# A change to a kernel

A Trainium2 kernel in Tile for eight cores. Each change is traced through the code before it is run; then its result is given, and at the end why.

## The inputs

From the reference program:

~~~python
D_MODEL = 2048
BATCH = 1
SEQ = 512
DEPTH = 1
CHUNK = 64
Q_BLOCK = 128
SB_HEADS = 8
SB_HEAD_DIM = 128
SB_WIDTH = SB_HEADS * SB_HEAD_DIM
SGU_GROUPS = 8
SGU_GROUP_DIM = 128
SGU_WIDTH = SGU_GROUPS * SGU_GROUP_DIM
SGU_LEN = 128
D_FF = 4 * D_MODEL
IN_COLS = 3 * SB_WIDTH + 2 * SGU_WIDTH + 2 * D_MODEL
EPS = 1e-6
kernel_name = "hybrid_stickbreak_sgu_block"
_drawn_inputs = setup_float32
def setup_float32(seed: int = 0) -> dict:
    key = jax.random.key(0)
    ks = jax.random.split(key, 16)
    f32 = jnp.float32
    nrm = lambda k, shape, s: jax.random.normal(k, shape, f32) * s
    return {
        "x": nrm(ks[0], (BATCH, SEQ, D_MODEL), 1.0),
        "g_mix": 1.0 + nrm(ks[1], (DEPTH, D_MODEL), 0.05),
        "w_in": nrm(ks[2], (DEPTH, D_MODEL, IN_COLS), D_MODEL ** -0.5),
        "g_q": 1.0 + nrm(ks[3], (DEPTH, SB_HEADS, SB_HEAD_DIM), 0.05),
        "g_k": 1.0 + nrm(ks[4], (DEPTH, SB_HEADS, SB_HEAD_DIM), 0.05),
        "sgu_ln_g": 1.0 + nrm(ks[5], (DEPTH, SGU_WIDTH), 0.05),
        "sgu_ln_b": nrm(ks[6], (DEPTH, SGU_WIDTH), 0.02),
        "w_spatial": nrm(ks[7], (DEPTH, SGU_GROUPS, SGU_LEN, SGU_LEN), SGU_LEN ** -0.5),
        "b_spatial": 1.0 + nrm(ks[8], (DEPTH, SGU_GROUPS, SGU_LEN), 0.05),
        "w_oa": nrm(ks[9], (DEPTH, SB_WIDTH, D_MODEL), SB_WIDTH ** -0.5),
        "w_ob": nrm(ks[10], (DEPTH, SGU_WIDTH, D_MODEL), SGU_WIDTH ** -0.5),
        "w_out": nrm(ks[11], (DEPTH, D_MODEL, D_MODEL), D_MODEL ** -0.5),
        "g_ff": 1.0 + nrm(ks[12], (DEPTH, D_MODEL), 0.05),
        "w_ff1": nrm(ks[13], (DEPTH, D_MODEL, D_FF), D_MODEL ** -0.5),
        "w_ff2": nrm(ks[14], (DEPTH, D_FF, D_MODEL), D_FF ** -0.5),
    }
def setup_float32(seed=0):
    import zlib
    import numpy as np
    out = dict(_drawn_inputs(seed))
    spreads = {}
    factors = {'g_q': 7.947, 'g_k': 7.617, 'sgu_ln_g': 3.799, 'sgu_ln_b': 8.0, 'b_spatial': 3.626}
    for name, (base, spread) in spreads.items():
        noise = np.random.default_rng([zlib.crc32(name.encode()), seed]).standard_normal(out[name].shape)
        drawn = base * np.exp(spread * noise) if base else spread * noise
        out[name] = __import__('jax').numpy.asarray(drawn.astype(out[name].dtype))
    for name, factor in factors.items():
        out[name] = (out[name] * factor).astype(out[name].dtype)
    return out
def setup_inputs():
    return {k: jnp.asarray(v).astype(jnp.bfloat16) for k, v in setup_float32(0).items()}
~~~

## The kernel

This version passes the check below.

~~~python
import concourse.bass as bass
from concourse import mybir
BF = mybir.dt.bfloat16
F32 = mybir.dt.float32
ALU = mybir.AluOpType
ACT = mybir.ActivationFunctionType
CORES = ("core_a", "core_b", "hbm")
GROUPS = [list(range(8))]
EPS = 1e-6
NEG = -30000.0
def input_shard_spec():
    return {
        "g_q": (None, CORES, None),
        "g_k": (None, CORES, None),
        "sgu_ln_g": (None, CORES),
        "sgu_ln_b": (None, CORES),
        "w_spatial": (None, CORES, None, None),
        "b_spatial": (None, CORES, None),
        "w_oa": (None, None, CORES),
        "w_ob": (None, None, CORES),
        "w_out": (None, None, CORES),
        "g_ff": (None, CORES),
        "w_ff1": (None, None, CORES),
        "w_ff2": (None, None, CORES),
    }
def kernel(tc, ins, outs):
    nc = tc.nc
    PE, V, S, G, SP = nc.tensor, nc.vector, nc.scalar, nc.gpsimd, nc.sync
    out = outs[0]
    x = ins["x"]
    ET = mybir.EngineType
    DEP = mybir.DependencyInfo(mybir.DependencyClass.Sync, mybir.DependencyReason.DATA)
    with (
        tc.sbuf_pool(name="const", bufs=1) as cp,
        tc.sbuf_pool(name="acts", bufs=1) as ap_,
        tc.sbuf_pool(name="tmp", bufs=4) as tp,
        tc.psum_pool(name="mm", bufs=4) as mmp,
        tc.psum_pool(name="zz", bufs=2) as zzp,
        tc.psum_pool(name="sm", bufs=2) as smp,
        tc.manual_schedule(engines={ET.PE, ET.Activation, ET.DVE, ET.SP}),
    ):
        last = {}
        T = {}
        waiting = []
        def defer(n, fn):
            waiting.append([n, fn])
        def MM(*a, **k):
            last["pe"] = PE.matmul(*a, **k)
            for w in waiting:
                w[0] -= 1
            while waiting and waiting[0][0] <= 0:
                waiting.pop(0)[1]()
        def TR(*a):
            last["pe"] = PE.transpose(*a)
        def mm(dt=F32, shape=None):
            return mmp.tile(shape or [128, 512], dt, name="mm", tag="mm")
        def sm(shape, dt=F32):
            return smp.tile(shape, dt, name="sm", tag="sm")
        def A(i, shape, name):
            return ap_.tile(shape, BF, name=name, tag=f"A{i}")
        x_sb = [A(i, [128, 2, 2048], f"x_sb{i}") for i in range(2)]
        for tb in range(2):
            SP.dma_start(out=x_sb[tb // 2][:, tb % 2, :], in_=x[0, tb * 128:(tb + 1) * 128, :])
        pid = SP.partition_id()
        w_in = ins["w_in"]
        def load_win(tile, c0, col, n):
            for kh in range(2):
                SP.dma_start(
                    out=tile[:, kh * 8:(kh + 1) * 8, c0:c0 + n],
                    in_=w_in[0, kh * 1024:(kh + 1) * 1024, bass.ds(pid * n + col, n)].rearrange("(k p) c -> p k c", p=128),
                )
        stag = cp.tile([128, 128], BF, name="stag")
        stag2 = cp.tile([128, 128], BF, name="stag2")
        V.memset(stag[:], 0.0)
        S.dma_start(out=stag[0:16, :], in_=ins["g_mix"][0, :].rearrange("(k p) -> k p", p=128))
        S.preload_act_table_set("gelu_and_others")
        onesf = cp.tile([128, 128], F32, name="onesf")
        V.memset(onesf[:], 1.0)
        identf = cp.tile([128, 128], F32, name="identf")
        G.affine_select(out=identf[:], in_=onesf[:], compare_op=ALU.is_equal, fill=0.0, base=0, pattern=[[-1, 128]], channel_multiplier=1)
        ident = cp.tile([128, 128], BF, name="ident")
        V.tensor_copy(ident[:], identf[:])
        mhalf = cp.tile([128, 4], F32, name="mhalf")
        V.memset(mhalf[:], -0.5)
        V.memset(stag2[:], 0.0)
        w_ga = A(4, [128, 16, 256], "w_ga")
        w_vv = A(5, [128, 16, 256], "w_vv")
        w_qk = A(6, [128, 16, 256], "w_qk")
        w_gb = A(7, [128, 16, 256], "w_gb")
        w_u = ap_.tile([128, 16, 128], BF, name="w_u", tag="G0")
        load_win(w_ga, 0, 5120, 256)
        for tb in range(2, 4):
            SP.dma_start(out=x_sb[tb // 2][:, tb % 2, :], in_=x[0, tb * 128:(tb + 1) * 128, :])
        load_win(w_qk, 0, 0, 128)
        load_win(w_qk, 128, 1024, 128)
        G.dma_start(out=stag2[0:1, :], in_=ins["g_q"][0, :, :])
        G.dma_start(out=stag2[1:2, :], in_=ins["g_k"][0, :, :])
        G.dma_start(out=stag2[2:3, :], in_=ins["sgu_ln_g"][:, :])
        G.dma_start(out=stag2[3:5, :], in_=ins["g_ff"][0, :].rearrange("(k p) -> k p", p=128))
        wsp = cp.tile([128, 128], BF, name="wsp")
        G.dma_start(out=wsp[:], in_=ins["w_spatial"][0, 0, :, :])
        rows = cp.tile([1, 2, 128], BF, name="rows")
        G.dma_start(out=rows[:, 0, :], in_=ins["sgu_ln_b"][:, :])
        G.dma_start(out=rows[:, 1, :], in_=ins["b_spatial"][0, :, :])
        load_win(w_vv, 0, 2048, 128)
        load_win(w_vv, 128, 4096, 128)
        load_win(w_u, 0, 3072, 128)
        load_win(w_gb, 0, 7168, 256)
        xo = ap_.tile([128, 4, 256], BF, name="xo")
        SP.dma_start(out=xo[:], in_=x[0, :, bass.ds(pid * 256, 256)].rearrange("(t p) c -> p t c", p=128))
        w_ab = ap_.tile([128, 2, 8, 256], BF, name="w_ab", tag="w_ab")
        w_ob, w_oa = w_ab[:, 0], w_ab[:, 1]
        w1 = [ap_.tile([128, 16, 256], BF, name=f"w1_{i}") for i in range(4)]
        w2 = [ap_.tile([128, 8, 2, 256], BF, name="w2_0")]
        queue = []
        def later(dst, src):
            queue.append((dst, src))
        def halves(tile, src, n):
            r = src.rearrange("(k p) c -> p k c", p=128)
            for kh in range(2):
                later(tile[:, kh * n:(kh + 1) * n, :], r[:, kh * n:(kh + 1) * n, :])
        later(w_ob, ins["w_ob"][0].rearrange("(k p) c -> p k c", p=128))
        later(w_oa, ins["w_oa"][0].rearrange("(k p) c -> p k c", p=128))
        def later_wo():
            T["w_o"] = ap_.tile([128, 16, 256], BF, name="w_o", tag="w_o")
            halves(T["w_o"], ins["w_out"][0], 8)
        for i in range(4):
            halves(w1[i], ins["w_ff1"][0, :, i * 256:(i + 1) * 256], 8)
        def later_w2(i):
            for j in range(2):
                later(w2[i][:, :, j, :], ins["w_ff2"][0].rearrange("(r f j p) c -> p f j r c", r=8, f=4, j=2, p=128)[:, i, j])
        later_w2(0)
        def pace(n=1):
            for _ in range(n):
                if queue:
                    dst, src = queue.pop(0)
                    d = SP.dma_start(out=dst, in_=src)
                    tc.add_manual_dep(d.ins, last["pe"].ins.name, DEP, reason="pace the weight loads")
        pc = cp.tile([128, 16], F32, name="pc")
        pc2 = cp.tile([128, 8], F32, name="pc2")
        gq = cp.tile([128, 1], F32, name="gq")
        trif = cp.tile([128, 128], F32, name="trif")
        tri = cp.tile([128, 128], BF, name="tri")
        mneg = cp.tile([128, 256], BF, name="mneg")
        nones = cp.tile([128, 128], BF, name="nones")
        epsc = cp.tile([128, 1], F32, name="epsc")
        nident = cp.tile([128, 128], BF, name="nident")
        onesm = cp.tile([128, 128], BF, name="onesm")
        ones1 = cp.tile([128, 1], BF, name="ones1")
        gk, lng, gff = pc2[:, 1:2], pc2[:, 2:3], pc2[:, 3:5]
        G.affine_select(out=trif[:], in_=onesf[:], compare_op=ALU.is_ge, fill=0.0, base=0, pattern=[[-1, 128]], channel_multiplier=1)
        def first_consts():
            ps = sm([128, 128], BF)
            TR(ps[:], stag[:], ident[:])
            V.tensor_copy(pc[:], ps[:, 0:16])
        def more_consts():
            V.tensor_scalar(tri[:], trif[:], -1.0, None, ALU.mult)
            V.memset(mneg[:, 128:256], 0.0)
            V.tensor_scalar(mneg[:, 0:128], trif[:], NEG, None, ALU.mult)
            V.memset(nones[:], -1.0)
            V.tensor_scalar(nident[:], identf[:], -1.0, None, ALU.mult)
            V.memset(epsc[:], EPS)
            V.memset(onesm[:], 1.0 / 128.0)
            V.memset(ones1[:], 1.0)
        xT = [A(2 + h, [128, 16, 256], f"xT{h}") for h in range(2)]
        ssq = cp.tile([128, 4], F32, name="ssq")
        r = cp.tile([128, 4], F32, name="r")
        rT = cp.tile([128, 512], F32, name="rT")
        def prep(tb):
            t = slice((tb % 2) * 128, (tb % 2) * 128 + 128)
            xs = x_sb[tb // 2][:, tb % 2, :]
            for kq in range(2):
                pt = mm(BF, [128, 8, 128])
                for k in range(8):
                    kk = kq * 8 + k
                    TR(pt[:, k, :], xs[:, kk * 128:(kk + 1) * 128], ident[:])
                nv = 3 if kq else 8
                V.tensor_tensor(
                    xT[tb // 2][:, kq * 8:kq * 8 + nv, t], pt[:, 0:nv],
                    pc[:, kq * 8:kq * 8 + nv].unsqueeze(2).to_broadcast([128, nv, 128]), ALU.mult)
                for k in range(nv, 8):
                    kk = kq * 8 + k
                    S.mul(xT[tb // 2][:, kk, t], pt[:, k, :], pc[:, kk:kk + 1])
        junk = ap_.tile([128, 2, 2048], BF, name="junk", tag="w_o")
        def squares(tb, eng):
            xs = x_sb[tb // 2][:, tb % 2, :]
            if eng is S:
                S.activation(junk[:, 0], xs, ACT.Square, accum_out=ssq[:, tb:tb + 1])
            else:
                V.scalar_tensor_tensor(junk[:, 1], xs, 1.0, xs, ALU.mult, ALU.mult, accum_out=ssq[:, tb:tb + 1])
        def stat(h):
            t = slice(2 * h, 2 * h + 2)
            V.tensor_scalar(r[:, t], ssq[:, t], 1.0 / 2048.0, EPS, ALU.mult, ALU.add)
            G.tensor_tensor(r[:, t], r[:, t], mhalf[:, 0:2], ALU.pow)
        rd = [cp.tile([128, 2, 128], F32, name=f"rd{h}") for h in range(2)]
        def rdiag(h):
            for b in range(2):
                V.tensor_scalar(rd[h][:, b], identf[:], r[:, 2 * h + b:2 * h + b + 1], None, ALU.mult)
        def rbc(h):
            ps = sm([128, 256])
            MM(ps[:], onesf[:], rd[h][:].rearrange("p a b -> p (a b)"), start=True, stop=True)
            V.tensor_copy(rT[:, hs(h)], ps[:])
        def hs(h):
            return slice(h * 256, h * 256 + 256)
        def rTb(h):
            return rT[:, hs(h)].unsqueeze(1).to_broadcast([128, 2, 256])
        def proj(ps, w, h, m):
            for k in range(16):
                MM(ps, w[:, k, m * 128:(m + 1) * 128], xT[h][:, k, :], start=(k == 0), stop=(k == 15))
        tga = ap_.tile([128, 2, 2, 256], F32, name="tga")
        tgb = ap_.tile([128, 2, 2, 256], F32, name="tgb")
        def gate_evac(ps, tg, h):
            V.tensor_tensor(tg[:, h], ps[:], rTb(h), ALU.mult)
        def gate_tanh(tg, h):
            S.activation(tg[:, h], tg[:, h], ACT.Tanh, scale=0.5)
        v_sb = ap_.tile([128, 4, 128], BF, name="v_sb")
        vg = ap_.tile([128, 4, 128], F32, name="vg")
        st = cp.tile([128, 4, 2], F32, name="st")
        def vv(tb):
            ps = mm(F32, [128, 256])
            for k in range(16):
                MM(ps[:], xT[tb // 2][:, k, (tb % 2) * 128:(tb % 2) * 128 + 128], w_vv[:, k, :], start=(k == 0), stop=(k == 15))
            S.mul(vg[:, tb, :], ps[:, 128:256], r[:, tb:tb + 1])
            V.tensor_scalar(v_sb[:, tb, :], ps[:, 0:128], r[:, tb:tb + 1], None, ALU.mult)
        def vgelu():
            for tb in range(4):
                S.activation(vg[:, tb, :], vg[:, tb, :], ACT.Gelu, accum_out=st[:, tb, 0:1])
                jk = tp.tile([128, 128], F32, name="jk", tag="jk", bufs=2)
                V.scalar_tensor_tensor(jk[:], vg[:, tb, :], 1.0, vg[:, tb, :], ALU.mult, ALU.mult, accum_out=st[:, tb, 1:2])
        st_all = cp.tile([128, 8, 8], F32, name="st_all")
        st4 = cp.tile([128, 4, 8], F32, name="st4")
        mom = cp.tile([128, 4, 2], F32, name="mom")
        rstd = cp.tile([128, 4], F32, name="rstd")
        vn = ap_.tile([128, 4, 128], BF, name="vn")
        cur = {}
        def open_group(outs_, n):
            cur["cm"] = tc.collective(replica_groups=GROUPS, shared_outs=outs_, sems=n)
            cur["cc"] = cur["cm"].__enter__()
            cur["i"] = 0
        def close_group():
            cur["cm"].__exit__(None, None, None)
        def allgather(dst, src):
            cc, i = cur["cc"], cur["i"]
            cur["i"] += 1
            cc.remote_dma_broadcast_einops(dst, src, remote_sem=cc.sems[i], repeat="R p f -> S p R f")
            cc.wait_inc(cc.sems[i], 16, acquire=[dst])
        def ln_exchange():
            allgather(st_all[:], st[:].rearrange("p a b -> p (a b)"))
        def ln_stats():
            V.tensor_tensor(st4[:], st_all[:, 0:4, :], st_all[:, 4:8, :], ALU.add)
            V.tensor_tensor(st4[:, 0:2, :], st4[:, 0:2, :], st4[:, 2:4, :], ALU.add)
            V.tensor_tensor(mom[:].rearrange("p a b -> p (a b)"), st4[:, 0, :], st4[:, 1, :], ALU.add)
            V.tensor_scalar(mom[:], mom[:], 1.0 / 1024.0, None, ALU.mult)
            V.tensor_tensor(rstd[:], mom[:, :, 0], mom[:, :, 0], ALU.mult)
            V.tensor_tensor(rstd[:], mom[:, :, 1], rstd[:], ALU.subtract)
            V.tensor_scalar(rstd[:], rstd[:], 0.0, EPS, ALU.max, ALU.add)
            G.tensor_tensor(rstd[:], rstd[:], mhalf[:], ALU.pow)
        def ln_apply():
            for tb in range(4):
                V.tensor_scalar(vn[:, tb, :], vg[:, tb, :], mom[:, tb, 0:1], rstd[:, tb:tb + 1], ALU.subtract, ALU.mult)
        wT = cp.tile([128, 128], BF, name="wT")
        bias2 = cp.tile([128, 128], F32, name="bias2")
        def spatial_consts():
            ps = sm([128, 128], BF)
            TR(ps[:], stag2[:], ident[:])
            V.tensor_copy(pc2[:], ps[:, 0:8])
            V.tensor_scalar(gq[:], pc2[:, 0:1], 128.0 ** -0.5, None, ALU.mult)
            ps = sm([128, 128], BF)
            TR(ps[:], wsp[:], ident[:])
            V.tensor_copy(wT[:], ps[:])
            V.memset(wT[64:128, 0:64], 0.0)
        rowsf = cp.tile([1, 3, 128], F32, name="rowsf")
        def spatial_consts2():
            V.tensor_copy(rowsf[:, 0:2, :], rows[:])
            ps = sm([1, 128])
            MM(ps[:], ones1[:], wT[:], start=True, stop=True)
            V.tensor_copy(rowsf[:, 2, :], ps[:])
        def spatial_consts3():
            ps = sm([128, 128])
            MM(ps[:], rowsf[:, 0, :], rowsf[:, 2, :], start=True, stop=False)
            MM(ps[:], onesf[0:1, :], rowsf[:, 1, :], start=False, stop=True)
            V.tensor_copy(bias2[:], ps[:])
        qn = ap_.tile([128, 512], BF, name="qn")
        kn = ap_.tile([128, 512], BF, name="kn")
        qs = [None, None]
        sq = [None, None]
        def qk_evac(h, ps):
            qs[h] = tp.tile([128, 2, 256], F32, name="qs", tag="f2")
            V.tensor_tensor(qs[h][:], ps[:], rTb(h), ALU.mult)
            sq[h] = tp.tile([128, 512], BF, name="sq", tag="b1")
            S.activation(sq[h][:], qs[h][:].rearrange("p a b -> p (a b)"), ACT.Square)
        def qk_norm(h):
            ms = sm([128, 512])
            MM(ms[:], onesm[:], sq[h][:], start=True, stop=True)
            fac = tp.tile([128, 2, 256], F32, name="fac", tag="f2")
            facf = fac[:].rearrange("p a b -> p (a b)")
            S.activation(facf, ms[:], ACT.Ln, bias=epsc[:, 0:1])
            S.activation(facf, facf, ACT.Exp, scale=-0.5)
            V.scalar_tensor_tensor(qn[:, hs(h)], qs[h][:, 0, :], gq[:, 0:1], fac[:, 0, :], ALU.mult, ALU.mult)
            V.scalar_tensor_tensor(kn[:, hs(h)], qs[h][:, 1, :], gk, fac[:, 1, :], ALU.mult, ALU.mult)
        ug = ap_.tile([128, 512], F32, name="ug")
        def uproj(h):
            ps = mm(F32, [128, 256])
            proj(ps[:], w_u, h, 0)
            V.tensor_tensor(ug[:, hs(h)], ps[:], rT[:, hs(h)], ALU.mult)
        def ugelu():
            S.activation(ug[:], ug[:], ACT.Gelu)
        o_snd = ap_.tile([128, 2, 256], BF, name="o_snd")
        s_snd = ap_.tile([128, 512], BF, name="s_snd")
        def sgu():
            ps = sm([128, 4, 128])
            for b in range(4):
                MM(ps[:, b, :], vn[:, b, :], wT[:], start=True, stop=True)
            t1 = tp.tile([128, 4, 128], F32, name="t1", tag="f2")
            V.scalar_tensor_tensor(t1[:], ps[:], lng, bias2[:].unsqueeze(1).to_broadcast([128, 4, 128]), ALU.mult, ALU.add)
            for h in range(2):
                V.tensor_tensor(s_snd[:, hs(h)], t1[:, 2 * h:2 * h + 2].rearrange("p a b -> p (a b)"), ug[:, hs(h)], ALU.mult)
            for h in range(2):
                allgather(T["s_all"][:, h], s_snd[:, hs(h)])
        class Att:
            def __init__(self, h):
                self.h, self.nb = h, 2 * h + 2
                self.width = [512] * h + [384]
                self.hi, self.lo, self.at, self.z = [], [], [], []
                self.cols = []
                for sb in range(self.nb):
                    t0 = 128 if sb == self.nb - 1 else 0
                    self.cols.append((sb // 2, (sb % 2) * 256, 256 - t0, t0))
            def scores(self, p):
                h = self.h
                if h == 0:
                    zt = mm()
                else:
                    zt = zzp.tile([128, 512], F32, name="zz", tag="zz")
                self.z.append(zt)
                for sb in (2 * p, 2 * p + 1):
                    _, c0, n, t0 = self.cols[sb]
                    first = sb % 2 == 0
                    if sb >= 2 * h:
                        MM(zt[:, c0:c0 + n], ident[:], mneg[:, 0:n], start=first, stop=False, skip_group_check=True)
                        first = False
                    MM(zt[:, c0:c0 + n], kn[:, sb * 128:(sb + 1) * 128], qn[:, h * 256 + t0:h * 256 + 256], start=first, stop=True, skip_group_check=True)
            def soft(self):
                n = self.h + 1
                ms = []
                for p in range(n):
                    w, z = self.width[p], self.z[p]
                    m = tp.tile([128, 512], F32, name="att_m", tag="f2")
                    V.tensor_scalar(m[:, 0:w], z[:, 0:w], 30.0, None, ALU.min)
                    S.activation(m[:, 0:w], m[:, 0:w], ACT.Exp)
                    S.activation(m[:, 0:w], m[:, 0:w], ACT.Ln, bias=1.0)
                    ms.append(m)
                for p in range(n):
                    w, z, m = self.width[p], self.z[p], ms[p]
                    sp = tp.tile([128, 512], F32, name="att_sp", tag="f2")
                    V.tensor_tensor(sp[:, 0:w], m[:, 0:w], z[:, 0:w], ALU.max)
                    a = tp.tile([128, 512], BF, name="att_hi", tag="b1")
                    b = tp.tile([128, 512], BF, name="att_lo", tag="b1")
                    V.tensor_copy(a[:, 0:w], sp[:, 0:w])
                    V.tensor_tensor(b[:, 0:w], sp[:, 0:w], a[:, 0:w], ALU.subtract)
                    self.hi.append(a)
                    self.lo.append(b)
            def tails(self):
                nb, cols = self.nb, self.cols
                for sb in range(nb - 1, -1, -1):
                    p, c0, n, t0 = cols[sb]
                    zt = self.z[p]
                    MM(zt[:, c0:c0 + n], tri[:], self.hi[p][:, c0:c0 + n], start=False, stop=False, skip_group_check=True)
                    for s2 in range(sb + 1, nb):
                        p2, c2, n2, t2 = cols[s2]
                        d = t2 - t0
                        MM(zt[:, c0 + d:c0 + d + n2], nones[:], self.hi[p2][:, c2:c2 + n2], start=False, stop=False, skip_group_check=True)
                    MM(zt[:, c0:c0 + n], nident[:], self.lo[p][:, c0:c0 + n], start=False, stop=True, skip_group_check=True)
                    if sb % 2 == 0:
                        w = self.width[p]
                        a = tp.tile([128, 512], BF, name="att_a", tag="b1")
                        S.activation(a[:, 0:w], zt[:, 0:w], ACT.Exp)
                        self.at.insert(0, a)
            def values(self):
                h = self.h
                po = sm([128, 256])
                for sb, (p, c0, n, t0) in enumerate(self.cols):
                    MM(po[:, t0:256], v_sb[:, sb, :], self.at[p][:, c0:c0 + n], start=(sb == 0), stop=(sb == self.nb - 1))
                V.tensor_copy(o_snd[:, h, :], po[:])
                allgather(T["o_all"][:, h], o_snd[:, h, :])
        m_snd = ap_.tile([128, 2, 2, 256], BF, name="m_snd")
        m_all = [None, None]
        tas = [None, None]
        def merge_a(h):
            pa = mm(F32, [128, 2, 256])
            for m in range(2):
                for k in range(8):
                    MM(pa[:, m, :], w_oa[:, k, m * 128:(m + 1) * 128], T["o_all"][:, h, k, :], start=(k == 0), stop=(k == 7))
            tas[h] = tp.tile([128, 2, 256], F32, name="ma", tag="ta", bufs=2)
            V.scalar_tensor_tensor(tas[h][:], tga[:, h], 1.0, pa[:], ALU.add, ALU.mult)
        def merge_b(h):
            for m in range(2):
                pb = mm(F32, [128, 256])
                for k in range(8):
                    MM(pb[:], w_ob[:, k, m * 128:(m + 1) * 128], T["s_all"][:, h, k, :], start=(k == 0), stop=(k == 7))
                tb_ = tp.tile([128, 256], F32, name="mb", tag="f1", bufs=2)
                V.scalar_tensor_tensor(tb_[:], tgb[:, h, m, :], 1.0, pb[:], ALU.add, ALU.mult)
                V.tensor_tensor(m_snd[:, h, m, :], tb_[:], tas[h][:, m, :], ALU.add)
                allgather(m_all[h][:, m], m_snd[:, h, m, :])
        xn = ap_.tile([128, 4, 256], BF, name="xn")
        g_snd = ap_.tile([128, 4, 2, 128], BF, name="g_snd")
        g_all = [None, None]
        sx = cp.tile([128, 4], F32, name="sx")
        sx_all = cp.tile([128, 8, 4], F32, name="sx_all")
        rr2 = cp.tile([128, 4], F32, name="rr2")
        def wout(h):
            def send(b):
                tb = 2 * h + b
                pt = sm([128, 2, 128], BF)
                for m in range(2):
                    TR(pt[:, m, :], xn[:, tb, m * 128:(m + 1) * 128], ident[:])
                V.tensor_tensor(g_snd[:, tb], pt[:], gff.unsqueeze(2).to_broadcast([128, 2, 128]), ALU.mult)
                allgather(g_all[h][:, b], g_snd[:, tb].rearrange("p a b -> p (a b)"))
                if tb == 3:
                    allgather(sx_all[:], sx[:])
                    close_group()
            for b in range(2):
                tb = 2 * h + b
                ps = mm(F32, [128, 256])
                n = 0
                for m in range(2):
                    for rk in range(8):
                        MM(ps[:], m_all[h][:, m, rk, b * 128:(b + 1) * 128], T["w_o"][:, rk * 2 + m, :], start=(n == 0), stop=(n == 15))
                        n += 1
                V.scalar_tensor_tensor(xn[:, tb, :], ps[:], 0.5, xo[:, tb, :], ALU.mult, ALU.add)
                jk = tp.tile([128, 256], BF, name="jk2", tag="jk", bufs=2)
                S.activation(jk[:], xn[:, tb, :], ACT.Square, accum_out=sx[:, tb:tb + 1])
                defer(8, lambda b=b: send(b))
        def ff_scale():
            V.tensor_reduce(rr2[:], sx_all[:].rearrange("p r t -> p t r"), mybir.AxisListType.X, ALU.add)
            V.tensor_scalar(rr2[:], rr2[:], 1.0 / 2048.0, EPS, ALU.mult, ALU.add)
            V.reciprocal(rr2[:], rr2[:])
        act_tag = [[2, 3, 4, 5], [6, 7, 0, 1]]
        act_all = [None, None]
        def ff1(h):
            for fp in range(4):
                ps = mm(F32, [128, 2, 2, 128])
                for j in range(2):
                    for k in range(16):
                        MM(ps[:, j], w1[fp][:, k, j * 128:(j + 1) * 128],
                           g_all[h][:, :, k // 2, (k % 2) * 128:(k % 2) * 128 + 128], start=(k == 0), stop=(k == 15))
                if h == 0 and fp == 0:
                    for hh in range(2):
                        act_all[hh] = [A(act_tag[hh][f], [128, 8, 512], f"act{hh}{f}") for f in range(4)]
                    open_group([a[:] for hh in range(2) for a in act_all[hh]], 8)
                a = tp.tile([128, 512], BF, name="ft", tag="ft", bufs=3)
                pf = ps[:].rearrange("p a b c -> p (a b c)")
                rl = tp.tile([128, 512], F32, name="rl", tag="f2")
                S.activation(rl[:], pf, ACT.Relu)
                V.tensor_tensor(a[:], rl[:], pf, ALU.mult)
                allgather(act_all[h][fp][:], a[:])
                yield fp
        y_snd = ap_.tile([128, 4, 256], BF, name="y_snd")
        def ff2(tb):
            h, b = tb // 2, tb % 2
            if tb == 0:
                for hh in range(2):
                    full[hh] = ap_.tile([128, 2, 2048], BF, name=f"full{hh}", tag=("G0", "o_all")[hh])
                open_group([f[:] for f in full], 6)
            f = full[h][:, b, :].rearrange("p (r c) -> p r c", r=8)
            o = out[0, tb * 128:(tb + 1) * 128, :].rearrange("p (r c) -> p r c", r=8)
            for c0, c1 in (((0, 256),) if tb < 3 else ((0, 128), (128, 256))):
                ps = mm(F32, [128, c1 - c0])
                n = 0
                for fp in range(4):
                    for rk in range(8):
                        for j in range(2):
                            MM(ps[:], act_all[h][fp][:, rk, j * 256 + b * 128:j * 256 + b * 128 + 128], w2[fp][:, rk, j, c0:c1], start=(n == 0), stop=(n == 63))
                            n += 1
                V.scalar_tensor_tensor(y_snd[:, tb, c0:c1], ps[:], rr2[:, tb:tb + 1], xn[:, tb, c0:c1], ALU.mult, ALU.add)
                for p0, p1 in (((0, 128),) if c0 == 0 else ((0, 64), (64, 128))):
                    allgather(f[p0:p1, :, c0:c1], y_snd[p0:p1, tb, c0:c1])
                    SP.dma_start(out=o[p0:p1, :, c0:c1], in_=f[p0:p1, :, c0:c1])
        full = [None, None]
        T["o_all"] = ap_.tile([128, 2, 8, 256], BF, name="o_all", tag="o_all")
        T["s_all"] = ap_.tile([128, 2, 8, 256], BF, name="s_all", tag="s_all")
        first_consts()
        squares(0, S)
        prep(0)
        prep(1)
        squares(1, V)
        ps0 = mm(F32, [128, 2, 256])
        def ga0(kh, m):
            for k in range(8 * kh, 8 * kh + 8):
                MM(ps0[:, m, :], w_ga[:, k, m * 128:(m + 1) * 128], xT[0][:, k, :], start=(k == 0 and m == 0), stop=(k == 15), skip_group_check=True)
        ga0(0, 0)
        ga0(0, 1)
        prep(2)
        stat(0)
        ga0(1, 0)
        prep(3)
        rdiag(0)
        squares(2, S)
        ga0(1, 1)
        ps1 = mm(F32, [128, 2, 256])
        def evac0():
            rbc(0)
            gate_evac(ps0, tga, 0)
            gate_tanh(tga, 0)
            squares(3, V)
            stat(1)
            rdiag(1)
            more_consts()
        defer(20, evac0)
        proj(ps1[:, 0, :], w_ga, 1, 0)
        proj(ps1[:, 1, :], w_ga, 1, 1)
        ps = mm(F32, [128, 2, 256])
        proj(ps[:, 0, :], w_qk, 0, 0)
        rbc(1)
        gate_evac(ps1, tga, 1)
        gate_tanh(tga, 1)
        S.preload_act_table_set("natural_log_exp_and_others")
        for h in range(2):
            m_all[h] = A(h, [128, 2, 8, 256], f"m_all{h}")
        open_group([T["o_all"][:], T["s_all"][:], st_all[:], m_all[0][:], m_all[1][:]], 9)
        spatial_consts()
        proj(ps[:, 1, :], w_qk, 0, 1)
        qk_evac(0, ps)
        ps = mm(F32, [128, 2, 256])
        defer(12, lambda: qk_norm(0))
        proj(ps[:, 0, :], w_qk, 1, 0)
        spatial_consts2()
        later_wo()
        proj(ps[:, 1, :], w_qk, 1, 1)
        pace(2)
        qk_evac(1, ps)
        att = [Att(0), Att(1)]
        att[0].scores(0)
        att[0].soft()
        defer(12, lambda: qk_norm(1))
        vv(0)
        pace(2)
        spatial_consts3()
        vv(1)
        pace(2)
        att[0].tails()
        att[1].scores(0)
        att[1].scores(1)
        att[1].soft()
        vv(2)
        pace(2)
        att[0].values()
        vv(3)
        pace(2)
        defer(8, att[1].tails)
        uproj(0)
        pace(2)
        S.preload_act_table_set("gelu_and_others")
        vgelu()
        ln_exchange()
        uproj(1)
        ugelu()
        att[1].values()
        ps = mm(F32, [128, 2, 256])
        proj(ps[:, 0, :], w_gb, 0, 0)
        ln_stats()
        proj(ps[:, 1, :], w_gb, 0, 1)
        pace()
        gate_evac(ps, tgb, 0)
        gate_tanh(tgb, 0)
        ln_apply()
        ps = mm(F32, [128, 2, 256])
        proj(ps[:, 0, :], w_gb, 1, 0)
        pace()
        sgu()
        proj(ps[:, 1, :], w_gb, 1, 1)
        gate_evac(ps, tgb, 1)
        gate_tanh(tgb, 1)
        merge_a(0)
        merge_a(1)
        for h in range(2):
            g_all[h] = ap_.tile([128, 2, 8, 256], BF, name=f"g_all{h}", tag=("G0", "o_all")[h])
        merge_b(0)
        merge_b(1)
        close_group()
        open_group([g_all[0][:], g_all[1][:], sx_all[:]], 5)
        wout(0)
        wout(1)
        w2.append(ap_.tile([128, 8, 2, 256], BF, name="w2_1", tag="w_ab"))
        w2.append(ap_.tile([128, 8, 2, 256], BF, name="w2_2", tag="s_all"))
        w2.append(ap_.tile([128, 8, 2, 256], BF, name="w2_3", tag="w_o"))
        for i in range(1, 4):
            later_w2(i)
        for h in range(2):
            for fp in ff1(h):
                if h == 0:
                    pace(2)
        close_group()
        assert not queue, len(queue)
        ff_scale()
        for tb in range(4):
            ff2(tb)
        close_group()
~~~

## The check

Each version is built for the chip and then run in the instruction-level simulator with its race detector on. The run must end, and the outputs must be finite and agree with the reference within bounds. A version can fail by a data race, a semaphore race, a deadlock, NaN or inf, wrong values, a read of memory that it has not written, or a refusal by the build. The simulator fills memory that was never written with NaN and refuses most reads of bytes that still belong to an earlier tile. Tile gives a tile its slot at its first write; tiles of one tag take their slots in the order in which the code first writes them, while other ready work may be reordered; a deadlock over slots is found when the kernel is built. The race detector takes semaphore waits and drains, with what follows from them, as order. Queue order serves between TensorE's matmuls and transposes, except in the row-tile case below; on another engine it does not order a compute instruction's write after an earlier compute instruction's read, whatever the distance. It also counts as data races, when nothing orders them, two engines on one PSUM bank and 32-partition quadrant, reads included; two matmuls from different row tiles of one tiling mode into one bank and quadrant; and two Pool instructions in which different Q7 cores both read or both write the same 16 partitions, the cores being counted from each operand's start partition. A wait on an engine's compute instruction covers its earlier compute instructions. Most reads of SBUF or PSUM bytes last written under another tensor's name are refused, padding included.

## Change 1, to the kernel above

~~~diff
--- before.py
+++ after.py
@@ -129,7 +129,6 @@
         def later_w2(i):
             for j in range(2):
                 later(w2[i][:, :, j, :], ins["w_ff2"][0].rearrange("(r f j p) c -> p f j r c", r=8, f=4, j=2, p=128)[:, i, j])
-        later_w2(0)
         def pace(n=1):
             for _ in range(n):
                 if queue:
@@ -494,16 +493,16 @@
         stat(0)
         ga0(1, 0)
         prep(3)
+        squares(3, V)
+        squares(2, S)
         rdiag(0)
-        squares(2, S)
+        stat(1)
         ga0(1, 1)
         ps1 = mm(F32, [128, 2, 256])
         def evac0():
             rbc(0)
             gate_evac(ps0, tga, 0)
             gate_tanh(tga, 0)
-            squares(3, V)
-            stat(1)
             rdiag(1)
             more_consts()
         defer(20, evac0)
@@ -549,7 +548,6 @@
         pace(2)
         defer(8, att[1].tails)
         uproj(0)
-        pace(2)
         S.preload_act_table_set("gelu_and_others")
         vgelu()
         ln_exchange()
@@ -560,14 +558,13 @@
         proj(ps[:, 0, :], w_gb, 0, 0)
         ln_stats()
         proj(ps[:, 1, :], w_gb, 0, 1)
-        pace()
+        pace(2)
         gate_evac(ps, tgb, 0)
         gate_tanh(tgb, 0)
         ln_apply()
         ps = mm(F32, [128, 2, 256])
+        defer(4, sgu)
         proj(ps[:, 0, :], w_gb, 1, 0)
-        pace()
-        sgu()
         proj(ps[:, 1, :], w_gb, 1, 1)
         gate_evac(ps, tgb, 1)
         gate_tanh(tgb, 1)
@@ -584,7 +581,7 @@
         w2.append(ap_.tile([128, 8, 2, 256], BF, name="w2_1", tag="w_ab"))
         w2.append(ap_.tile([128, 8, 2, 256], BF, name="w2_2", tag="s_all"))
         w2.append(ap_.tile([128, 8, 2, 256], BF, name="w2_3", tag="w_o"))
-        for i in range(1, 4):
+        for i in range(4):
             later_w2(i)
         for h in range(2):
             for fp in ff1(h):
~~~

### Trace

1. Hunks in order.
 - Hunk 1 drops `later_w2(0)` from the first fill of `queue`, so two DMAs into tile `w2_0` leave it.
 - Hunk 2 moves `squares(3, V)` and `stat(1)` out of `evac0` to just after `prep(3)`. It touches `junk[:,1]`, `ssq[:,3]` and `r[:,2:4]`, and `squares(2, S)` now comes before `rdiag(0)`.
 - Hunk 3 removes a `pace(2)` after `uproj(0)`.
 - Hunk 4 turns one `pace()` into `pace(2)`, removes the other, and makes `sgu` a `defer(4, sgu)` ahead of `proj(ps[:, 0, :], w_gb, 1, 0)`.
 - Hunk 5 makes the late loop `range(4)`.

2. Does the queue still drain? The first fill is `w_ob`, `w_oa` and eight halves of `w1`, ten entries. `later_wo()` appends two, giving 12. The paces are one `pace(2)` after the qk projection and four after `vv(0)` to `vv(3)`, 10 in all, then the new `pace(2)` makes 12. Entries 11 and 12 are the `w_o` halves, issued before `wout`. The late loop appends 8, and four trips of `pace(2)` in `ff1(0)` remove 8. `assert not queue` holds.

3. Does any load come too late for its reader, or name the wrong tile? `w2` starts as `[w2_0]`, three tiles are appended, and only then does `later_w2(i)` index 0..3. Trip fp=0 now loads `w2_0`, fp=1 `w2_1`, fp=2 `w2_2`, fp=3 `w2_3`. The first reader is `ff2(0)`, written after both `ff1` loops, and Tile makes its matmuls wait on those DMAs. Every byte of `w2_0` is written by j=0 and j=1.

4. Could SP block in a cycle on slots? `w2_1` needs `w_ab` free, whose last readers are in `merge_b(1)`. `w2_2` needs `s_all`, last read there too. `w2_3` needs `w_o`, last read in `wout(1)`. All those matmuls precede `ff1` on PE. The added dependency points at `last["pe"]`, an already issued matmul. The next SP work is the output stores in `ff2`. No edge leads back. For `w_o`, the earlier tile of the tag is `junk`, whose last writer is `squares(2, S)` or `squares(3, V)`, both long before entry 11.

5. Moved statistics: is each operand ready? `squares(3, V)` reads `x_sb[1][:,1]`, loaded by SP before the `w_qk` windows and already needed by `prep(3)`. `stat(1)` reads `ssq[:,2:4]`: column 2 from S, column 3 from V, both now written earlier in code. V waits for S there. S reaches `squares(2, S)` after the `S.mul` of `prep(3)`, which wait on transposes and on V instructions that stand before `stat(1)`, so V's wait ends.

6. Does the new order race on `r`? V runs `rdiag(0)`, which reads `r[:,0:2]` after the Pool `pow` of `stat(0)`. It then writes `r[:,2:4]`, different bytes. The Pool `pow` of `stat(1)` reads and writes columns 2:4, after a Tile dependency on V. Both Pool operations start at partition 0, so each Q7 core keeps its own 16 partitions, as the Trainium skill's GPSIMD page describes. `rdiag(1)` stays in `evac0`, after `stat(1)`. Both V operations have all operands starting at partition 0. `junk[:,1]` is only written, never read.

7. Does `evac0` still fit? Its `rbc(0)` takes the same second `sm` tile; `gate_evac`, `gate_tanh`, `rdiag(1)` and `more_consts` follow. `rbc(1)` runs after 32 projection matmuls plus 16, well beyond the 20 of the defer. `rd[1]` therefore has its writer before its reader in code.

8. The deferred `sgu`: is `waiting` empty when it is queued? `att[1].tails` had count 8 and popped inside the 16 matmuls of `uproj(0)`. So matmul k=3 of the `w_gb` projection fires `sgu`. Its four matmuls go to an `sm` bank, while the open group sits in an `mm` bank. The Trainium skill's PSUM page says a `start` clears bits only in its own bank and quadrants, so the open group keeps its sums. Inner `MM` calls find an empty list.

9. Are the inputs of `sgu` written? `vn` comes from `ln_apply()`, just before. `wT`, `bias2`, `lng` are earlier; `ug` comes from `ugelu()`. PE stalls on V for `vn`, and V's remaining work there, `gate_evac(ps, tgb, 0)`, needs only completed matmuls. No cycle forms.

10. Collective order: `values` takes 0, `ln_exchange` 1, `values` 2, `sgu` 3 and 4, `merge_b` 5 to 8. That is nine for `sems=9`, in the same order. `sm` and `f2` first writes also keep their order.

11. Forecast: nothing open remains. The riskiest new access is `sgu` inside an open accumulation, closed by `ps = sm([128, 4, 128])`, a separate bank. The version is expected to pass.

Verdict before the run: it passes the check (chance of passing: 91 in 100).

### Result

The version passed the check.

## Why change 1 passed

A near version read memory that it had not written, or went out of bounds:

~~~text
concourse.bass_interp.WorkerFailure: Worker process crashed during simulation: 1 (exit code 1), 2 (exit code 1), 3 (exit code 1), 4 (exit code 1), 5 (exit code 1), 6 (exit code 1), 7 (exit code 1), 8 (exit code 1)
Worker 1 raised RuntimeError: Attempt to read data for sbuf tensor ssq_186 (id: 41) accessed memory that's partially uninitialized
(The other workers' errors are in this exception's `raised`, and on stderr.)
~~~

From that version to this one:

~~~diff
--- before.py
+++ after.py
@@ -495,7 +495,7 @@
         prep(3)
         squares(3, V)
+        squares(2, S)
         rdiag(0)
         stat(1)
-        squares(2, S)
         ga0(1, 1)
         ps1 = mm(F32, [128, 2, 256])
~~~

The easiest place to break was the moved `stat(1)`. Its first line, `V.tensor_scalar(r[:, t], ssq[:, t], ...)`, reads `ssq[:, 2:4]`. Column 3 comes from `squares(3, V)` and column 2 only from `squares(2, S)`, through `accum_out=ssq[:, tb:tb + 1]`.

In this version both calls stand before `stat(1)`, so Tile has recorded a ScalarE write for the VectorE read to wait on.

The near version placed `squares(2, S)` after `stat(1)`. At that point column 2 had no earlier writer, and Tile tracks dependencies from the accesses already traced. The message agrees: a read of `ssq_186` "accessed memory that's partially uninitialized", which fits one of two columns written. It names the tensor, not the instruction; `stat(1)` is the reader, since no other line reads column 2 and the moved `squares(2, S)` is the only line that differs. The rule comes from the code order and the message.

In the earlier kernel `stat(1)` sat in `evac0`, deferred past `squares(2, S)`.

The deferred `sgu` also holds: it writes its own `sm` bank while the open projection stays in an `mm` bank.

On a chip. No chip run of this version is shown, and a pass in the simulator leaves that open.

The trace in hindsight. The forecast was right, and step 5 decided it: "column 2 from S, column 3 from V, both now written earlier in code". Step 11 nevertheless ranked `sgu` as the riskiest access.

Step 9 is false where it says V's remaining work "needs only completed matmuls". `ln_stats()` also precedes `ln_apply()` on V and reads `st_all`, so V waits for the eight cores' sends, each adding 2 to the count, 16 in all. That closes too: each core sends from `st`, filled by `vgelu()` before `sgu`, and none of those sends waits on `sgu`.

Recounts agree elsewhere: 12 queued against 12 paced, then 8 against 8; the fourth matmul fires `sgu`; nine collectives. The pass settles the slot and deadlock doubts of steps 4 and 9 for the build and simulator.

To carry over. When a statistics read such as `stat(1)` is moved earlier, list every column it reads and check that each column's writer, on whichever engine, still stands before it in the code.
